# A change to a kernel

A Trainium2 kernel in Tile. Each change is traced through the code before it is run; then its result is given, and at the end why.

## The inputs

From the reference program:

~~~python
D_MODEL = 1024
BATCH = 1
SEQ = 512
DEPTH = 2
N_A_LAYERS = DEPTH // 2
N_B_LAYERS = DEPTH - N_A_LAYERS
LRU_WIDTH = D_MODEL * 3 // 2
LRU_BLOCKS = 16
LRU_BLOCK_W = LRU_WIDTH // LRU_BLOCKS
CONV_WIDTH = 4
LRU_C = 8.0
N_Q_HEADS = 16
N_KV_HEADS = 2
GROUP = N_Q_HEADS // N_KV_HEADS
HEAD_DIM = 64
ATT_WIDTH = N_Q_HEADS * HEAD_DIM
WINDOW = 128
BLOCK = 128
EPS = 1e-6
DEPTH_2 = 1
H_NSA = 4
H_DIL = 6
H_SB = 6
DIL_PAIRS = ((128, 1), (512, 4), (2048, 16))
N_DIL_GROUPS = len(DIL_PAIRS)
H_PER_DIL = H_DIL // N_DIL_GROUPS
CMP_LEN = 32
CMP_STRIDE = 16
CMP_HIDDEN = 128
SEL_BLOCK = 64
SEL_TOPK = 16
WIN_NSA = 512
Q_BLOCK = 128
D_FF = 4 * D_MODEL
N_SOFTMAX_HEADS = H_NSA + H_DIL
RMS_EPS = 1e-6
NEG_INF = -1e30
FORCE_BONUS = 1e4
NSA_Q_W = H_NSA * HEAD_DIM
NSA_KV_W = 6 * HEAD_DIM
NSA_GATE_W = 3 * H_NSA
DIL_W = 3 * H_DIL * HEAD_DIM
SB_W = 3 * H_SB * HEAD_DIM
D_PROJ = NSA_Q_W + NSA_KV_W + NSA_GATE_W + DIL_W + SB_W
D_CAT = (H_NSA + H_PER_DIL + H_SB) * HEAD_DIM
def setup_inputs(seed=0):
    out = dict(first_inputs(seed))
    for name, value in second_inputs(seed + 1).items():
        if name != "x":
            out[name + "_2"] = value
    return out
def setup_inputs(seed=0):
    import zlib
    import numpy as np
    out = dict(_drawn_inputs(seed))
    spreads = {}
    factors = {'a_norm_g': 4.885,
     'a_gate_r_b': 8.0,
     'a_gate_i_b': 8.0,
     'kv_norm_g': 8.0,
     'k_norm_g': 8.0,
     'b_norm_g': 8.0,
     'q_norm_g': 8.0,
     'sinks': 27.627,
     'norm_mix_2': 18.774,
     'norm_mlp_2': 27.88,
     'qk_gain_nsa_2': 40.587,
     'qk_gain_dil_2': 53.004,
     'cmp_pe_2': 24.816}
    for name, (base, spread) in spreads.items():
        noise = np.random.default_rng([zlib.crc32(name.encode()), seed]).standard_normal(out[name].shape)
        drawn = base * np.exp(spread * noise) if base else spread * noise
        out[name] = jnp.asarray(drawn.astype(out[name].dtype))
    for name, factor in factors.items():
        out[name] = (out[name] * factor).astype(out[name].dtype)
    return out
~~~

## The kernel

This version passes the check below. Parts that the changes do not touch are left out, as marked.

~~~python
from contextlib import ExitStack
from itertools import cycle
import numpy as np
import concourse.bass as bass
import concourse.tile as tile
from concourse import mybir
F32 = mybir.dt.float32
F32R = mybir.dt.float32r
I32 = mybir.dt.int32
AF = mybir.ActivationFunctionType
OP = mybir.AluOpType
AX = mybir.AxisListType
P = 128
S = 512
D = 1024
KT = D // P
NB = S // P
EPS = 1e-6
FAR = 1e32
BIG = 3e38
SL_B = [float(np.float32(2.0 ** (-8.0 * (h + 1) / 16))) for h in range(16)]
SL_2 = [float(np.float32(2.0 ** (-8.0 * (i + 1) / 10))) for i in range(10)]
SL_DIL = SL_2[:6]
SL_NSA = SL_2[6:]
LN2_HI = 0.693359375
LN2_LO = -2.12194440e-4
ORDER = mybir.DependencyInfo(mybir.DependencyClass.NoSync, mybir.DependencyReason.DATA)
HI = 0
POOL_FROM = (0, 0)
YS = 4
PQ = (4, 4)
OF = (True, True)
Q = [0.5, 0.5, 1.0, 0.3]
ORDER_C = ["nq", "nk", "ss1", "svs", "d0", "dvs", "d1", "d2", "ss2", "out1"]
RL, HB, WD, ZB, SP_ = 3, 14, 8, 8, 12
POOL_S = [(), (), (), (0, 1, 2, 3)]
POOL_D = [(1, 3), (1, 3), (1, 3), (1, 3)]
NI = 0
WB = 6
A8, C4, RW, PB, YB = 4, 5, 5, 6, 3
R = [1.0, 6.0, 0.713, 4.0, 4.0, 6.0, 4.0, 2.0, 2.4, 4.0, 2.0, 4.0]
class Program:
    def __init__(self, ctx, tc, d):
        self.ctx, self.tc, self.nc, self.d = ctx, tc, tc.nc, d
        pool = lambda name, bufs: ctx.enter_context(tc.tile_pool(name=name, bufs=bufs))
        self.const = pool("const", 1)
        self.xp = pool("xres", 1)
        self.xh = pool("xhl", 2)
        self.wr = pool("wraw", 2)
        self.ws = pool("wsplit", WB)
        self.sm = pool("small", 40)
        self.psum = ctx.enter_context(tc.tile_pool(name="psum", bufs=1, space=bass.MemoryType.PSUM))
        self.flip = 0
        self.q = ""
        self.role = {}
    def phase(self, name, **roles):
        ph = ExitStack()
        self.tp = ph.enter_context(self.tc.tile_pool(name=name, bufs=1))
        self.roles(**roles)
        return ph
    def roles(self, **roles):
        for k, v in roles.items():
            self.role[k] = self.role[v] if v in self.role else cycle(v)
    def ps(self, role):
        if role in "so":
            role += self.q
        tag = "b" + next(self.role[role])
        return self.psum.tile([P, 512], F32, name="ps_" + role[0], tag=tag, bufs=1)
    def small(self, n, name="c"):
        if name in ("nry", "r64", "rh"):
            return self.sm.tile([P, 8], F32, name=name, tag=name, bufs=2)[:, :n]
        if name in ("cms", "cry", "crt"):
            return self.sm.tile([P, 8], F32, name=name, tag=name, bufs=1)[:, :n]
        if name[:2] in ("ms", "hr", "nr", "nv"):
            return self.sm.tile([P, 32], F32, name=name, tag="sd", bufs=6)[:, :n]
        w = 8 if n <= 8 else 32
        return self.sm.tile([P, w], F32, name=name, tag=f"s{w}", bufs=30 if w == 8 else 4)[:, :n]
    def tmp(self, shape, tag, bufs, dt=F32, name=None):
        return self.tp.tile(shape, dt, name=name or tag, tag=tag, bufs=bufs)
    def nat(self, shape=(P, 512), dt=F32):
        return self.tmp(list(shape), "nat", self.nats, dt)
    def evac(self, out, in_):
        self.flip ^= 1
        if self.flip:
            self.nc.scalar.activation(out, in_, AF.Copy)
        else:
            self.nc.vector.tensor_copy(out, in_)
    def split(self, hi, lo, src, pool=False):
        self.nc.scalar.activation(hi, src, AF.Copy)
        self.low(lo, src, hi, pool)
    def low(self, lo, src, hi, pool):
        eng = self.nc.gpsimd if pool else self.nc.vector
        eng.tensor_tensor(lo, src, hi.bitcast(F32), OP.subtract)
    def rsqrt(self, v, n, name="rs"):
        nc = self.nc
        y = self.small(n, name + "y")
        t = self.small(n, name + "t")
        nc.vector.tensor_scalar(y.bitcast(I32), v.bitcast(I32), -0.5, 1597463007.0, OP.mult, OP.add)
        for _ in range(3):
            nc.vector.scalar_tensor_tensor(t, y, -0.5, y, OP.mult, OP.mult)
            nc.vector.tensor_tensor(t, t, v, OP.mult)
            nc.vector.scalar_tensor_tensor(y, t, 1.5, y, OP.add, OP.mult)
        return y
    def wchunk(self, src, n, kper, per, gains=None):
        nc = self.nc
        raw = self.wr.tile([P, 1024], F32, name="raw", tag="raw")
        nc.sync.dma_start(raw[:, :kper * n], src)
        out = []
        for k0 in range(0, kper, per):
            ks = range(k0, min(k0 + per, kper))
            m = len(ks) * n
            hi = self.ws.tile([P, 512], F32R, name="whi", tag="whi")[:, :m]
            lo = self.ws.tile([P, 512], F32R, name="wlo", tag="wlo")[:, :m]
            src_ = raw[:, k0 * n:k0 * n + m]
            nc.scalar.activation(hi, src_, AF.Copy)
            self.low(lo, src_, hi, self.pool_low)
            out.append((ks, hi.rearrange("p (k n) -> p k n", n=n), lo.rearrange("p (k n) -> p k n", n=n)))
        return out
    def linear(self, src, kt, n, xs, token_major, banks, kper=2):
        nc = self.nc
        nb = NB if token_major else n // P
        for c in range(kt // kper):
            for ks, hi, lo in self.wchunk(src[c], n, kper, 2 if n <= 256 else 1):
                for b in range(nb):
                    if c == 0 and ks[0] == 0:
                        banks.append(self.ps("d"))
                    for j in range(len(ks)):
                        k = c * kper + ks[j]
# ... lines 129 to 131 left out
                        if token_major:
                            out = banks[b][:, :n]
                            nc.tensor.matmul(out, lhsT=xhi[:, m], rhs=hi[:, j], start=first, stop=False)
                            nc.tensor.matmul(out, lhsT=xhi[:, m], rhs=lo[:, j], start=False, stop=False)
                            nc.tensor.matmul(out, lhsT=xlo[:, m], rhs=hi[:, j], start=False, stop=last)
# ... lines 137 to 141 left out
    def linear2(self, src, xs, outs, cls=False):
        nc = self.nc
        banks = []
        for c in range(2):
            for ks, hi, lo in self.wchunk(src[c], 256, 4, 2):
                for b in range(NB):
# ... lines 148 to 151 left out
                    for j in range(2):
                        k = 4 * c + ks[j]
                        xhi, xlo = xs(k)
                        for i, (a_, b_) in enumerate(((xhi, hi), (xhi, lo), (xlo, hi))):
                            mm = nc.tensor.matmul(out, lhsT=a_[:, t], rhs=b_[:, j], start=k == 0 and i == 0 and b % 2 == 0,
                                                  stop=k == KT - 1 and i == 2 and b % 2 == 1)
                            if k == 0 and i == 0:
                                if b % 2 == 0:
                                    opener = mm.ins
                                else:
                                    self.tc.add_manual_dep(mm.ins, opener.name, ORDER, reason="opens the bank")
                    yield
        outs += [banks[b // 2][:, b % 2 * 256:b % 2 * 256 + 256] for b in range(NB)]
    def run(self, *gens):
        for _ in self.mix(*gens):
            pass
# ... lines 168 to 180 left out
    def setup(self):
        nc, d, const = self.nc, self.d, self.const
        t = lambda name, shape, dt=F32: const.tile(shape, dt, name=name)
        self.x = [self.xp.tile([P, S], F32, name=f"x{k}") for k in range(KT)]
        self.gains = t("gains", [P, 5, KT])
        self.ident = t("ident", [P, P])
        self.apar = t("apar", [P, 8, 12])
        self.ones = t("ones", [P, 1])
        self.fac = t("fac", [P, 32])
        nc.scalar.dma_start(self.gains, d["gains"])
        nc.vector.memset(self.ones, 1.0)
        self.load_x = True
    def warm(self):
        nc = self.nc
        z = self.tmp([P, 512], "tmp", 6)
        nc.vector.memset(z, 0.0)
        ps = self.ps("d")
        for i in range(4):
            nc.tensor.matmul(ps, lhsT=z[:, :P], rhs=z, start=i == 0, stop=i == 3)
    def prep(self, gain):
        self.x2 = [None, None]
        self.ready = {}
        self.x_gain = gain
    def early(self, n):
        for k in range(n):
            self.xs(k)
            yield
    def xs(self, k):
        nc = self.nc
        if k not in self.ready:
            if self.x2[k // 4] is None:
                self.x2[k // 4] = self.xh.tile([P, 4, 2, S], F32R, name="xhl", tag="xhl")
# ... lines 213 to 222 left out
        return self.ready[k]
    def stats(self, bank, sq_tile, rows=True, cls=False):
        nc = self.nc
        acc = []
# ... lines 227 to 257 left out
    def add_residual(self, banks, m0):
        for j, b in enumerate(banks):
            self.nc.vector.tensor_tensor(self.x[m0 + j], b, self.x[m0 + j], OP.add)
    def lam_const(self):
# ... lines 262 to 264 left out
        c = lambda name: self.const.tile([P, n], F32, name=name)
        z, q, r, p, w, u = (c(f"lam{i}") for i in range(6))
        qi = self.const.tile([P, n], I32, name="lamqi")
# ... lines 268 to 300 left out
    def layer_a(self):
        nc, d = self.nc, self.d
        self.pool_low = False
        with self.phase("a", d="012345", t="67"):
# ... lines 305 to 336 left out
            def gate(g):
                gt = []
                yield from self.linear(d["a_w_in"][2 * g + 1], KT, 384, self.xs, False, gt)
                out = []
                for j in range(3):
                    gn = tmp()
                    nc.vector.tensor_tensor(gn, gt[j], self.rb, OP.mult)
                    gg = t("gg", 6)
                    nc.scalar.activation(gg, gn, AF.Tanh, scale=0.5)
                    nc.vector.scalar_tensor_tensor(gg, gg, 1.0, gn, OP.add, OP.mult)
                    out.append(gg)
                st[g].append(out)
            def recur(g):
# ... lines 350 to 376 left out
                if g == 3:
                    y.append(self.xh.tile([P, 4, 2, S], F32R, name="y3", tag="xhl"))
# ... lines 379 to 394 left out
            for m in range(2):
# ... lines 396 to 399 left out
                self.add_residual(out, 4 * m)
    def head_norm(self, raws, heads, fac=None, off=0):
        nc = self.nc
        n = heads * 64
        ms = self.small(NB * heads, "ms")
        for t in range(NB):
            sq = self.tmp([P, 256], "sq", 2)
            nc.gpsimd.tensor_tensor(sq[:, :n], raws[t][:, :n], raws[t][:, :n], OP.mult)
            nc.vector.tensor_reduce(ms[:, t * heads:(t + 1) * heads],
                                    sq[:, :n].rearrange("p (h e) -> p h e", h=heads), AX.X, OP.add)
# ... lines 410 to 417 left out
        for t in range(NB):
            r = raws[t][:, :n].rearrange("p (h e) -> p h e", h=heads)
            nc.vector.tensor_tensor(r, r, y[:, t * heads:(t + 1) * heads].unsqueeze(2).to_broadcast([P, heads, 64]), OP.mult)
    def urgent(self):
        return self.tc.high_priority(HI)
    def take(self, banks, n):
        out = []
        with self.urgent():
            for t in range(NB):
                r = self.tmp([P, 256], "raw", self.raws) if n <= 256 else self.nat()
                self.evac(r[:, :n], banks[t][:, :n])
                out.append(r)
        return out
    def flip_in(self, src, n, role="t"):
        ps = self.ps(role)
        for i in range(n):
            self.nc.tensor.transpose(ps[:, i * P:(i + 1) * P], src(i), self.ident)
        return ps
    def stack(self, src, heads, dst, ts):
        src = src.rearrange("p (h e) -> p h e", h=heads)
        for h0 in range(0, heads, 4):
            s = self.tmp([P, 4, 2, 64], self.stk, self.stks, F32R, "stk")
            self.split(s[:, :, 0], s[:, :, 1], src[:, h0:h0 + 4], True)
            yield
            ps = self.flip_in(lambda i: s[:, i].rearrange("p c e -> p (c e)").bitcast(F32), 4)
            self.evac(dst[:, h0:h0 + 4, ts], ps.rearrange("p (h t) -> p h t", h=4))
        yield
    def double(self, src, heads, dst, ts):
        nc = self.nc
        s = self.tmp([P, heads, 2, 2, 64], self.stk, self.stks, F32R, "stk")
        v = src.unsqueeze(2).to_broadcast([P, heads, 2, 64])
        self.split(s[:, :, 0], s[:, :, 1], v)
        yield
        ps = self.flip_in(lambda i: s[:, i // 2, i % 2].rearrange("p u e -> p (u e)").bitcast(F32), 2 * heads)
        self.evac(dst[:, :, :, ts], ps[:, :2 * heads * P].rearrange("p (h c t) -> p h c t", h=heads, c=2))
        yield
    def softmax(self, p, sc, tab, slope, neg, den):
        nc = self.nc
        nc.vector.tensor_tensor_reduce(p, sc, tab, slope, BIG, OP.add, OP.min, neg)
        nc.scalar.activation(p, p, AF.Exp, bias=neg, scale=-1.0, accum_out=den)
    def acc(self, group, out, lhsT, rhs, last=False):
        mm = self.nc.tensor.matmul(out, lhsT=lhsT, rhs=rhs, start=not group, stop=last)
        for m in group if last else group[:1]:
            self.tc.add_manual_dep(mm.ins, m.name, ORDER, reason="one group per bank")
        group.append(mm.ins)
    def ptile(self):
        return self.tmp([P, self.pw], "p" + self.q, self.pbs if not self.q else PQ[int(self.q) - 1])
    def turned2(self, blocks):
        n = len(blocks) * P
        ps = self.flip_in(lambda i: blocks[i], len(blocks), "s")
        hi, lo = self.tmp([P, 512], "pt", 4, F32R, "pth"), self.tmp([P, 512], "pt", 4, F32R, "ptl")
        self.split(hi[:, :n], lo[:, :n], ps[:, :n])
        return hi, lo
    def vsplit(self, dst, src, heads, scale):
        v = src.rearrange("p (h e) -> p h e", h=heads)
        self.nc.scalar.activation(dst[:, :, 0:64], v, AF.Copy, scale=scale)
        self.nc.vector.scalar_tensor_tensor(dst[:, :, 64:128], v, scale, dst[:, :, 0:64].bitcast(F32), OP.mult, OP.subtract)
    def fold(self, out, o, n, j):
        if n == 512:
            for c in (0, 256):
                self.fold(out[:, c:c + 256], o[:, c:c + 256], 256, j)
            return
        a_, b_ = slice(64 * j, 64 * j + 64), slice(64 - 64 * j, 128 - 64 * j)
        t = self.tmp([P, 256], "fold", 2)
        tv = t if len(o.shape) == 2 else t.rearrange("p (a q) -> p a q", a=o.shape[1])
        ov = out if len(o.shape) == 2 else out.rearrange("p (a q) -> p a q", a=o.shape[1])
        self.nc.scalar.activation(tv[a_], o[b_], AF.Copy)
        self.nc.vector.tensor_tensor(ov[a_], o[a_], tv[a_], OP.add)
    def pipeline(self, units, old_first=False):
        depth = max(len(u) for u in units)
        for i in range(len(units) + depth - 1):
            for j in range(depth)[::-1] if old_first else range(depth):
                if 0 <= i - j < len(units) and j < len(units[i - j]):
                    units[i - j][j]()
            yield
    @staticmethod
    def idle(n):
        for _ in range(n):
            yield
    @staticmethod
    def seq(*gs):
        for g in gs:
            yield from g
    def layer_b(self):
        nc, d = self.nc, self.d
        self.pool_low, self.nats, self.pbs, self.stks, self.raws, self.pw, self.stk = True, 1, 5, 3, 8, 528, "stk"
        with self.phase("b", d="01", s="234", t="5", o="67"):
            one = lambda name, shape, dt=F32: self.tmp(shape, name, 1, dt)
# ... lines 506 to 509 left out
            def consts():
                yield from self.idle(3)
                nc.sync.dma_start(self.rows, d["rows"].partition_broadcast(P))
                nc.sync.dma_start(self.fac, d["fac"])
                nc.sync.dma_start(near, d["near"])
                yield from self.idle(6)
                nc.vector.tensor_scalar(nsink, self.rows[:, 512:528], -1.0, None, OP.mult)
                nc.vector.tensor_tensor(gqk, self.rows[:, 0:64], self.rows[:, 64:128], OP.mult)
                yield from self.idle(5)
                nc.vector.tensor_scalar(self.rb, self.rb, 0.5, None, OP.mult)
# ... lines 520 to 524 left out
            def q_chunk(c, half):
                banks = []
                yield from self.linear2(d["b_w_q"][2 * c + half], self.xs, banks)
                if half == 0:
                    q[c] = big("q").rearrange("p a b s -> p (a b) s")
                raws = self.take(banks, 256)
                banks.clear()
                yield
                self.head_norm(raws, 4, self.fac[:, 8 * c + 4 * half:8 * c + 4 * half + 4])
                yield
                for t in range(NB):
                    yield from self.stack(raws[t], 4, q[c][:, 4 * half:4 * half + 4], slice(t * P, (t + 1) * P))
            def kv_chunk():
                banks = []
                x2, done = [big("xk0"), big("xk1")], {}
                def xk(k):
                    t = x2[k // 4]
                    if k not in done:
                        done[k] = t[:, k % 4, 0], t[:, k % 4, 1]
                        g = self.gains[:, 1, k:k + 1]
                        nc.scalar.activation(done[k][0], self.x[k], AF.Copy, scale=g)
                        nc.vector.scalar_tensor_tensor(done[k][1], self.x[k], g, done[k][0].bitcast(F32), OP.mult, OP.subtract)
                    return done[k]
                yield from self.linear2(d["w_kv"], xk, banks)
                raws = self.take(banks, 256)
                banks.clear()
                x2.clear()
                done.clear()
                yield
                for t in range(NB):
                    self.vsplit(vx[:, t], raws[t][:, 128:256], 2, self.rstd[:, t:t + 1])
                self.head_norm(raws, 2)
                yield
                for t in range(NB):
                    r = raws[t][:, :P].rearrange("p (h e) -> p h e", h=2)
                    nc.vector.tensor_tensor(r, r, gqk.unsqueeze(1).to_broadcast([P, 2, 64]), OP.mult)
                    yield from self.double(r, 2, kt, slice(t * P, (t + 1) * P))
# ... lines 562 to 575 left out
            def attend(c):
                y[c] = big("y")
                units = []
                for hp in range(4):
                    ctx = {}
                    for b in range(NB):
                        units.append(unit(c, hp, b, ctx))
                yield from self.pipeline(units)
            def unit(c, hp, b, ctx):
                nk = 2 if b else 1
                n = nk * P
                u = {}
                def s1():
                    sc = self.ps("s")
                    p = u["p"] = self.ptile().rearrange("p (j n) -> p j n", j=2)
                    g = 8 * c + 2 * hp
                    den, neg = self.small(2, "den"), self.small(2, "neg")
                    nc.gpsimd.tensor_copy(p[:, :, n], nsink[:, g:g + 2])
                    for j in range(2):
                        h = 2 * hp + j
                        out = sc[:, j * 256:j * 256 + n]
                        for i in range(2):
                            nc.tensor.matmul(out, lhsT=q[c][:, h, b * P:(b + 1) * P],
                                             rhs=kt[:, c, i, (b + 1 - nk) * P:(b + 1) * P], start=i == 0, stop=i == 1)
                    for j in range(2):
                        h = 2 * hp + j
                        out = sc[:, j * 256:j * 256 + n]
                        nc.vector.tensor_tensor_reduce(p[:, j, :n], out, near[:, 256 - n:], SL_B[8 * c + h], nsink[:, g + j:g + j + 1],
                                                       OP.add, OP.min, neg[:, j:j + 1])
                        nc.scalar.activation(p[:, j, :n + 1], p[:, j, :n + 1], AF.Exp, bias=neg[:, j:j + 1], scale=-1.0,
                                             accum_out=den[:, j:j + 1])
                    u["den"] = den
                def s1b():
                    p, den = u["p"], u["den"]
                    nc.vector.reciprocal(den, den)
                    if c == 1 and (hp, b) >= POOL_FROM:
                        nc.gpsimd.tensor_tensor(p[:, :, :n], p[:, :, :n], den.unsqueeze(2).to_broadcast([P, 2, n]), OP.mult)
                        return
                    for j in range(2):
                        nc.vector.tensor_scalar(p[:, j, :n], p[:, j, :n], den[:, j:j + 1], None, OP.mult)
                def s2():
                    u["pt"] = self.turned2([u["p"][:, j, i * P:(i + 1) * P] for i in range(nk) for j in range(2)])
                def s3():
                    if b % 2 == 0:
                        ctx["o"] = self.ps("o")
                    o = ctx["o"]
                    out = o[:, (b % 2) * 256:(b % 2) * 256 + 256]
                    for i in range(nk):
                        for e in range(2):
                            nc.tensor.matmul(out, lhsT=vx[:, b + 1 - nk + i, c], rhs=u["pt"][e][:, i * 256:(i + 1) * 256],
                                             start=i == 0 and e == 0, stop=i == nk - 1 and e == 1)
                    if b % 2 == 0:
                        return
                    ov = o.rearrange("p (b j q) -> p b j q", b=2, j=2)
                    if b == 1:
                        ctx["y"] = self.tmp([P, S], "ys", YS)
                    half = ctx["y"][:, (b // 2) * 256:(b // 2) * 256 + 256]
                    for j in range(2):
                        self.fold(half, ov[:, :, j], 256, j)
                def s4():
                    if b == NB - 1 and (c, hp) in ready:
                        finish()
                    elif b == NB - 1:
                        late[c, hp] = finish
                def finish():
                    g = gate[c, hp]
                    nc.vector.tensor_tensor(g, g, ctx["y"], OP.mult)
                    self.split(y[c][:, hp, 0], y[c][:, hp, 1], g, True)
                return [s1, s1b, s2, s3, s4]
            ys = lambda k: (y[k // 4][:, k % 4, 0], y[k // 4][:, k % 4, 1])
            outs = [[] for _ in range(4)]
# ... lines 647 to 652 left out
            self.run(self.head(kv, 17), (self.head(qs[0][0], 2), R[0]))
            rest = self.seq(qs[0][0], kv, qs[0][1], self.mix(attend(0), (self.seq(qs[1][0], qs[1][1]), R[2])), attend(1))
            self.run(self.seq(self.head(qs[0][1], 17), self.head(qs[1][0], 17), self.head(qs[1][1], 17)),
                     (rest, R[1]))
            self.run(self.seq(gs[0][0], gs[0][1], gs[1][0], gs[1][1], self.switch("01234567"), self.head(lin[0], 4), self.head(lin[1], 4)), (rest, R[3]))
            for j in range(4):
                if j == 2:
                    self.prep(self.gains[:, 3])
                self.run(lin[j], (self.early(4) if j > 1 else self.idle(0), 1.0))
                self.add_residual(outs[j], 2 * j)
    def switch(self, order):
        self.roles(d=order)
        return
        yield
    @staticmethod
    def head(gen, n):
        for _ in range(n):
            try:
                next(gen)
            except StopIteration:
                return
            yield
    def mixers(self):
        nc, d = self.nc, self.d
        self.pool_low, self.nats, self.pbs, self.stks, self.raws, self.pw, self.stk = True, 3, PB, 3, RW, 512, "nat"
        with self.phase("c", d="01", s="234", t="5", o="67"):
            t = lambda name, shape, dt=F32: self.tmp(shape, name, 1, dt)
            a8 = lambda name, shape, dt=F32R: self.tmp(shape, "a8", A8, dt, name)
            c4 = lambda name, shape, dt=F32R, tag="c4": self.tmp(shape, tag, 2 if tag == "cat" else C4, dt, name)
            tiny = lambda shape: self.tmp(shape, "tiny", 4)
            qkt = lambda name: a8(name, [P, 2, 2, S])
            cons = t("cons", [P, 1798])
            scanm, tri = cons[:, 1024:1536], cons[:, 1536:1664]
            ctab = cons[:, 1664:1792].rearrange("p (b n) -> p b n", b=NB)
            bsel, hsel = cons[:, 1792:1796], cons[:, 1796:1798]
            gk = t("gk", [P, 4, 64])
            pe = t("pe", [P, 2, 16])
            w2 = t("w2", [P, 2, 64])
            g12 = t("g12", [P, NB, 12])
            kc = t("kc", [P, 2, 32], F32R)
            vc = t("vc", [P, P])
            tk, vst, cat = {}, {}, {}
            first = a8("sqk", [P, 2, 2, S])
            win2 = self.tmp([P, 1032], "wct", 1, name="win").rearrange("p (c n) -> p c n", c=2)
            win = [win2[:, c] for c in range(2)]
            def consts():
                yield from self.idle(2)
                rows = self.ptile()
                nc.sync.dma_start(rows, d["rows"][:512].partition_broadcast(P))
# ... lines 702 to 711 left out
            def stick_chunk(p):
                banks = []
                yield from self.linear(d["w_sqk"][p], KT, 256, self.xs, False, banks, kper=4)
                dst = tk["s", p] = qkt("sqk") if p else first
                for i in range(2):
                    r = self.nat()
                    nc.vector.tensor_tensor(r, banks[i], self.rb, OP.mult)
                    self.split(dst[:, i, 0], dst[:, i, 1], r, True)
                    yield
            def raw_chunk():
                banks = []
                yield from self.linear(d["w_g1"], KT, 396, self.xs, True, banks)
                vst[0] = c4("vst", [P, NB, 2, P])
                vst["d0"] = c4("vd0", [P, NB, 2, P])
                raws = []
                for b in range(NB):
                    self.vsplit(vst[0][:, b], banks[b][:, P:256], 2, self.rstd[:, b:b + 1])
                    raws.append(tiny([P, P]))
                    nc.scalar.activation(raws[b], banks[b][:, :P], AF.Copy, scale=self.rstd[:, b:b + 1])
                    nc.scalar.activation(g12[:, b], banks[b][:, 384:396], AF.Tanh, scale=self.rh[:, b:b + 1])
                    self.vsplit(vst["d0"][:, b], banks[b][:, 256:384], 2, self.rstd[:, b:b + 1])
# ... lines 733 to 735 left out
                for b in range(NB):
                    ps = self.flip_in(lambda i: raws[b], 1)
                    for c in range(2):
                        o0 = 1 + b * P
# ... lines 740 to 743 left out
            def v_chunk(g, dsts, off=0):
                banks = []
                yield from self.linear2(d["w_g"][g], self.xs, banks, cls=off > 0)
                tiles = dsts()
                for b in range(NB):
                    for i in range(2):
                        self.vsplit(tiles[i][:, b], banks[b][:, i * P:i * P + P], 2, self.rstd[:, off + b:off + b + 1])
                    yield
            def stick_v():
                for i in (1, 2):
                    vst[i] = c4("vst", [P, NB, 2, P])
                return vst[1], vst[2]
            def dil_v():
                for i in ("d1", "d2"):
                    vst[i] = c4("vd", [P, NB, 2, P])
                return vst["d1"], vst["d2"]
            def q_chunk():
                banks = []
                yield from self.linear2(d["w_g"][0], self.xs, banks)
                tk["nq"] = a8("nq", [P, 4, S])
                raws = self.take(banks, 256)
                banks.clear()
                yield
                self.head_norm(raws, 4, self.fac[:, 16:20])
                yield
                for b in range(NB):
                    yield from self.stack(raws[b], 4, tk["nq"], slice(b * P, (b + 1) * P))
            def k_chunk():
                banks = []
                yield from self.linear2(d["w_g"][1], self.xs, banks)
                tk["nk"] = qkt("nk")
                vst["n"] = c4("vn", [P, NB, 2, P])
                raws = self.take(banks, 128)
                for b in range(NB):
                    self.vsplit(vst["n"][:, b], banks[b][:, 128:256], 2, self.rstd[:, b:b + 1])
                banks.clear()
                yield
                self.head_norm(raws, 2)
                yield
                for b in range(NB):
                    kv = raws[b][:, :P].rearrange("p (h e) -> p h e", h=2)
                    nc.vector.tensor_tensor(kv, kv, gk[:, 0:2], OP.mult)
                    yield from self.double(kv, 2, tk["nk"], slice(b * P, (b + 1) * P))
            def dil_chunk(g, name, gains, fac, off):
                banks = []
                yield from self.linear2(d["w_g"][g], self.xs, banks, cls=off > 0)
                raws = self.take(banks, 256)
                banks.clear()
                yield
                self.head_norm(raws, 4, fac, off)
                yield
                dst = tk[name] = qkt(name)
                for b in range(NB):
                    if gains:
                        v = raws[b][:, 256 - 64 * gains:].rearrange("p (h e) -> p h e", e=64)
                        nc.vector.tensor_tensor(v, v, gk[:, 3].unsqueeze(1).to_broadcast([P, gains, 64]), OP.mult)
                    ps = self.flip_in(lambda i: raws[b][:, i * P:(i + 1) * P], 2)
                    ts = slice(b * P, (b + 1) * P)
                    self.split(dst[:, :, 0, ts], dst[:, :, 1, ts], ps[:, :256].rearrange("p (i t) -> p i t", i=2))
                    yield
            def scores(out, q, k, rows, qs, ks):
                for i, (a_, b_) in enumerate(((0, 0), (0, 1), (1, 0))):
                    nc.tensor.matmul(out, lhsT=q[rows, a_, qs], rhs=k[rows, b_, ks], start=i == 0, stop=i == 2)
            def stick(p):
                ctx = {}
                return [stick_unit(p, j, bp, ctx) for j in range(2) for bp in range(2)]
            def stick_unit(pr, j, bp, ctx):
                rows = slice(64 * j, 64 * j + 64)
                u = {"p": [], "pt": []}
                def s1(k):
                    def f():
                        b = 2 * bp + k
                        n = (b + 1) * P
                        sc = self.ps("s")
                        qk = tk["s", pr]
                        scores(sc[:, :n], qk[:, 0], qk[:, 1], rows, slice(b * P, n), slice(0, n))
                        beta, fail = self.ptile(), self.ptile()
                        nc.scalar.activation(fail[:, :n], sc[:, :n], AF.Sigmoid, scale=-0.125)
                        nc.scalar.activation(beta[:, :n], sc[:, :n], AF.Sigmoid, scale=0.125)
                        nc.gpsimd.tensor_tensor(beta[:, b * P:n], beta[:, b * P:n], tri, OP.mult)
                        nc.vector.tensor_tensor_scan(fail[:, :n][:, ::-1], fail[:, :n][:, ::-1],
                                                     scanm[:, 512 - n:][:, ::-1], 1.0, OP.mult, OP.max)
                        nc.vector.tensor_tensor(beta[:, :n - 1], beta[:, :n - 1], fail[:, 1:n], OP.mult)
                        u["p"].append(beta)
                    return f
                def s2():
                    blk = lambda k, i: u["p"][k][:, i * P:(i + 1) * P]
                    for i0 in range(0, 2 * bp + 2, 2):
                        ii = [i for i in (i0, i0 + 1) if i <= 2 * bp + 1]
                        u["pt"].append(self.turned2([blk(k, i) for i in ii for k in range(2) if k or i <= 2 * bp]))
                def s3():
                    if bp == 0:
                        ctx["o", j], ctx["g", j] = self.ps("o"), []
                    o, group = ctx["o", j], ctx["g", j]
                    c0 = 256 * bp
                    for i in range(2 * bp + 2):
                        pt = u["pt"][i // 2]
                        w, out = (256, o[:, c0:c0 + 256]) if i <= 2 * bp else (P, o[:, c0 + P:c0 + 256])
                        at = i % 2 * 256
                        for e in range(2):
                            self.acc(group, out, vst[pr][:, i, j], pt[e][:, at:at + w], bp == 1 and i == 3 and e == 1)
                    if bp == 1:
                        if j == 0:
                            ctx["y"] = self.tmp([P, S], "y", YB)
                        self.fold(ctx["y"], o, 512, j)
                        if j == 1:
                            tk["y", pr] = ctx["y"]
                return [s1(0), s1(1), s2, s3]
            def compress():
                for c in range(2):
                    ww = self.ptile()[:, :512].rearrange("p (l n) -> p l n", n=32)
                    wx = a8("wx", [P, 2048])[:, :1024].rearrange("p (l e n) -> p l e n", e=2, n=32)
                    nc.gpsimd.memset(ww[:, :, 31:32], 0.0)
                    wv = win[c][:, 1:513].rearrange("p (m s) -> p s m", s=16)
                    for i in range(2):
                        nc.vector.tensor_tensor(ww[:, 8 * i:8 * i + 8, :31], wv[:, 0::2, i:i + 31],
                                                pe[:, c, 8 * i:8 * i + 8].unsqueeze(2).to_broadcast([P, 8, 31]), OP.add)
                    self.split(wx[:, :, 0], wx[:, :, 1], ww)
                    yield
                    hid = self.ps("k")
                    for part in range(4):
                        raw1 = self.nat()
                        both = c4("w1", [P, 4, 2, P], tag="cat")
                        nc.sync.dma_start(raw1, d["cmp_w1"][c, part])
                        r1 = raw1.rearrange("p (l n) -> p l n", n=P)
                        self.split(both[:, :, 0], both[:, :, 1], r1, True)
                        for j in range(4):
                            l = part * 4 + j
                            nc.tensor.matmul(hid[:64, :256], lhsT=wx[:, l].rearrange("p e n -> p (e n)"),
                                             rhs=both[:, j].rearrange("p e n -> p (e n)"), start=l == 0, stop=l == 15)
                        yield
                    h, u, h4 = tiny([P, 32]), tiny([P, 32]), tiny([P, 4, 32])
                    hc, hs = tiny([P, P]), tiny([P, P])
                    nc.scalar.activation(hc[:64], hid[:64, :P], AF.Copy)
                    nc.vector.tensor_tensor(hs[:64], hid[:64, P:256], hc[:64], OP.add)
                    ps = self.ps("k")
                    nc.tensor.transpose(ps[:, :64], hs[:64], self.ident[:64, :64])
                    nc.scalar.activation(h, ps[:, 0:32], AF.Copy)
                    nc.vector.tensor_tensor(h, ps[:, 32:64], h, OP.add)
                    nc.vector.tensor_tensor(u, h, h, OP.mult)
                    nc.vector.tensor_scalar(u, u, 0.044715, 1.0, OP.mult, OP.add)
                    nc.vector.tensor_tensor(u, u, h, OP.mult)
                    nc.scalar.activation(u, u, AF.Tanh, scale=0.7978845608028654)
                    nc.vector.scalar_tensor_tensor(u, u, 1.0, h, OP.add, OP.mult)
                    nc.vector.tensor_scalar(h4, u.unsqueeze(1).to_broadcast([P, 4, 32]), 0.5, None, OP.mult)
                    ps = self.ps("k")
                    nc.tensor.matmul(ps[:, 0:64], lhsT=h4.rearrange("p a n -> p (a n)"), rhs=w2[:, c], start=True, stop=True)
                    if c == 1:
                        nc.vector.tensor_copy(vc[:, 0:64], ps[:, 0:64])
                        yield
                        return
                    kv = tiny([P, 64])
                    nc.vector.tensor_copy(kv, ps[:, 0:64])
                    sq = tiny([P, 64])
                    ms = self.small(1, "cms")
                    nc.scalar.activation(sq, kv, AF.Square, accum_out=ms)
                    nc.vector.tensor_scalar(ms, ms, 1.0 / 64, EPS, OP.mult, OP.add)
                    r = self.rsqrt(ms, 1, "cr")
                    kn = tiny([P, 64])
                    nc.vector.scalar_tensor_tensor(kn, kv, r, gk[:, 2], OP.mult, OP.mult)
                    s = [self.tmp([P, 2, 64], "tiny", 4, F32R, "kn") for _ in range(2)]
                    self.split(s[0], s[1], kn.unsqueeze(1).to_broadcast([P, 2, 64]), True)
                    pt = self.flip_in(lambda i: s[i].rearrange("p u e -> p (u e)").bitcast(F32), 2, "k")
                    self.evac(kc, pt[:, :256].rearrange("p (c t) -> p c t", c=2)[:, :, 0:32])
                    yield
            def cmp_unit(b):
                u = {}
                b4 = lambda v: v.unsqueeze(2).to_broadcast([P, 4, 32])
                def s1():
                    sc = self.ps("s")
                    for h in range(4):
                        for i in range(2):
                            nc.tensor.matmul(sc[:, 32 * h:32 * h + 32], lhsT=tk["nq"][:, h, b * P:(b + 1) * P], rhs=kc[:, i],
                                             start=i == 0, stop=i == 1)
                    s = u["s"] = tiny([P, 4, 32])
                    ng, dn, cf = self.small(4, "cng"), self.small(4, "cdn"), self.small(4, "ccf")
                    nc.vector.tensor_tensor(s, sc[:, :P].rearrange("p (h n) -> p h n", h=4),
                                            ctab[:, b].unsqueeze(1).to_broadcast([P, 4, 32]), OP.add)
                    nc.vector.tensor_tensor(s, s, b4(self.fac[:, 28:32]), OP.mult)
                    nc.vector.tensor_reduce(ng, s, AX.X, OP.min)
                    nc.vector.tensor_scalar(ng, ng, 1e29, None, OP.min)
                    nc.vector.tensor_tensor(s, s, b4(ng), OP.subtract)
                    nc.scalar.activation(s, s, AF.Exp, scale=-1.0)
                    nc.vector.tensor_reduce(dn, s, AX.X, OP.add)
                    nc.vector.tensor_scalar(dn, dn, 1e-30, None, OP.max)
                    nc.vector.reciprocal(cf, dn)
                    nc.vector.tensor_tensor(cf, cf, g12[:, b].rearrange("p (h c) -> p h c", h=4)[:, :, 0], OP.mult)
                    nc.vector.tensor_tensor(s, s, b4(cf), OP.mult)
                def s2():
                    ps = self.flip_in(lambda i: u["s"].rearrange("p h n -> p (h n)"), 1, "s")
                    nc.vector.tensor_tensor(ct[0][:, b], ps[:, :P].unsqueeze(1).to_broadcast([P, 2, P]),
                                            hsel.unsqueeze(2).to_broadcast([P, 2, P]), OP.mult)
                return [s1, s2]
            def nsa(pr):
                ctx = {}
                return [nsa_unit(pr, b, r, ctx) for b in range(NB) for r in range(2)]
            def nsa_unit(pr, b, r, ctx):
                n = (b + 1) * P
                u = {"p": [], "pt": []}
                def s1():
                    den, neg = self.small(2, "den"), self.small(2, "neg")
                    scs = [self.ps("s") for _ in range(2)]
                    for j in range(2):
                        for i in range(2):
                            nc.tensor.matmul(scs[j][:, :n], lhsT=tk["nq"][:, 2 * pr + j, b * P:n], rhs=tk["nk"][:, r, i, :n],
                                             start=i == 0, stop=i == 1)
                    for j in range(2):
                        p = self.ptile()
                        self.softmax(p[:, :n], scs[j][:, :n], cons[:, 512 - n:512], SL_NSA[2 * pr + j], neg[:, j:j + 1], den[:, j:j + 1])
                        u["p"].append(p)
                    u["den"] = den
                def s2():
                    den = u["den"]
                    nc.vector.reciprocal(den, den)
                    c = 6 * pr + 1 + r
                    nc.vector.tensor_tensor(den, den, g12[:, b, c:c + 4:3], OP.mult)
                    for j in range(2):
                        p = u["p"][j]
                        nc.gpsimd.tensor_tensor(p[:, :n], p[:, :n], den[:, j:j + 1].to_broadcast([P, n]), OP.mult)
                def s3():
                    for i0 in range(0, b + 1, 2):
                        u["pt"].append(self.turned2([u["p"][j][:, i * P:(i + 1) * P] for i in range(i0, min(i0 + 2, b + 1)) for j in range(2)]))
# ... lines 966 to 989 left out
            def dil_head(h, ctx):
                rows = slice(64 * h, 64 * h + 64)
                p0, p12 = [], []
                st = {}
                def near(bp):
                    def f():
                        if bp == 0:
# ... lines 997 to 1013 left out
                    def f():
                        sc = self.ps("s")
                        p = self.ptile()
                        for c in range(4):
                            s = slice(c * P, (c + 1) * P)
                            scores(sc[:, s], tk["dq"][:, g], tk["dk"][:, g], rows, s, s)
                        for c in range(4):
                            s = slice(c * P, (c + 1) * P)
                            at = slice(4 * g + c, 4 * g + c + 1)
                            self.softmax(p[:, s], sc[:, s], cons[:, 768 + P * g:896 + P * g], SL_DIL[2 + 2 * g + h],
                                         st["n1"][:, at], st["d1"][:, at])
                        p12.append(p)
# ... lines 1026 to 1080 left out
                def diag(b):
                    return p0[b // 2][:, b % 2 * 256 + (P if b else 0):][:, :P]
                def prev(b):
                    return p0[b // 2][:, b % 2 * 256:b % 2 * 256 + P]
# ... lines 1085 to 1155 left out
            def nsa_all():
                self.roles(s1="23")
                ct.append(self.tmp([P, 1032], "wct", 1, name="ct")[:, :1024].rearrange("p (b j q) -> p b j q", b=NB, j=2))
                un = nsa(0)
                return self.pipeline(un[:2] + [cmp_unit(b) for b in range(NB)] + un[2:] + nsa(1), OF[0])
# ... lines 1161 to 1164 left out
            def out1():
                late.append(self.xh.tile([P, 4, 2, S], F32R, name="late", tag="xhl"))
                put(0, 0)
                put(1, 1)
                for j in range(4):
                    yield from self.out_part(d["w_out_2"][j][0:2], 4, ys, j)
# ... lines 1171 to 1212 left out
    def out_part(self, src, kt, xs, j):
        banks = []
        yield from self.linear(src, kt, 256, xs, False, banks)
        self.add_residual(banks, 2 * j)
        yield
    def mlp(self):
        nc, d = self.nc, self.d
        self.pool_low = False
        half = lambda n: slice(256 * n, 256 * n + 256)
        with self.phase("m", d="0123", t="7", e="4567"):
# ... lines 1223 to 1227 left out
            def up(g):
                banks = []
                yield from self.linear(d["w_up"][g], KT, 512, self.xs, False, banks)
                for j in range(4):
                    r = t("relu", RL)
                    hs[g, j] = t("hs", HB)
                    nc.scalar.activation(r, banks[j], AF.Relu)
                    nc.vector.scalar_tensor_tensor(hs[g, j], banks[j], 0.0, r, OP.max, OP.mult)
            def turned(n, h):
                ps = self.ps("d")
                for j in range(4):
                    nc.tensor.transpose(ps[:, j * P:(j + 1) * P], self.x[4 * h + j][:, n * P:(n + 1) * P], self.ident)
                return ps
            def down(c):
# ... lines 1242 to 1259 left out
                for n, (s, m, fs, fm) in enumerate(steps):
                    bank = [self.ps("e") for _ in range(2)]
                    ops = []
                    for p in range(4):
# ... lines 1264 to 1269 left out
                        wh, wl = (self.ws.tile([P, 512], F32R, name=n_, tag=n_) for n_ in ("whi", "wlo"))
# ... lines 1271 to 1283 left out
            def product(bank, ops, p, i):
                for k, (x_, y_) in enumerate(ops[0]):
                    nc.tensor.matmul(bank, lhsT=x_[:, i * P:(i + 1) * P], rhs=y_, start=p == 0 and k == 0, stop=p == 3 and k == 2)
# ... lines 1287 to 1294 left out
                def finish(acc, part, tok, col, more=None):
                    r = r2[:, 2 * tok + i:2 * tok + i + 1]
                    v(acc, acc, part, OP.add)
                    nc.vector.scalar_tensor_tensor(acc, acc, r, turned(2 * tok + i, col), OP.mult, OP.add)
                    if more is not None:
                        nc.vector.scalar_tensor_tensor(acc, more, r, acc, OP.mult, OP.add)
                    nc.sync.dma_start(d["out"][2 * tok + i][:, col], acc)
# ... lines 1302 to 1329 left out
def program(tc, d):
    with ExitStack() as ctx:
        p = Program(ctx, tc, d)
        p.setup()
        p.layer_a()
        p.layer_b()
        p.mixers()
        p.mlp()
def wide(w, groups, kper=2):
    kt = w.shape[0] // P
    out = []
    for cols in groups:
        g = w[:, cols].reshape(kt // kper, kper, P, len(cols)).transpose(0, 2, 1, 3)
        out.append(g.reshape(kt // kper, P, kper * len(cols)))
    return np.ascontiguousarray(np.stack(out))
# ... lines 1345 to 1378 left out
    stk = lambda j: r(st + P * j, st + P * j + P)
# ... lines 1380 to 1417 left out
def build(d):
    import concourse.bacc as bacc
    nc = bacc.Bacc("TRN2", target_bir_lowering=False, num_devices=1)
    aps = {n: nc.dram_tensor(n, a.shape, mybir.dt.from_np(a.dtype), kind="ExternalInput").ap() for n, a in d.items()}
    aps["out"] = nc.dram_tensor("out", (NB, P, 2, 512), F32, kind="ExternalOutput").ap()
    with tile.TileContext(nc, schedule_with_timeline_sim=True) as tc:
        program(tc, aps)
    return nc
def kernel(**inputs):
    from concourse.bass_utils import run_bass_kernel_spmd
    d = arrange({k: np.asarray(v) for k, v in inputs.items()})
    nc = build(d)
    res = run_bass_kernel_spmd(nc, [d], core_ids=[0])
    out = res.results[0]["out"]
    return np.ascontiguousarray(out.reshape(1, S, D))
~~~

## The check

Each version is built for the chip and then run in the instruction-level simulator with its race detector on. The run must end, and the outputs must be finite and agree with the reference within bounds. A version can fail by a data race, a semaphore race, a deadlock, NaN or inf, wrong values, a read of memory that it has not written, or a refusal by the build. The simulator fills memory that was never written with NaN and refuses most reads of bytes that still belong to an earlier tile. Tile gives a tile its slot at its first write; tiles of one tag take their slots in the order in which the code first writes them, while other ready work may be reordered; a deadlock over slots is found when the kernel is built.

## Change 1, to the kernel above

~~~diff
--- before.py
+++ after.py
@@ -29,6 +29,8 @@
 POOL_FROM = (0, 0)
 YS = 4
 PQ = (4, 4)
+PT = (4, 4, 2)
+NAT = 2
 OF = (True, True)
 Q = [0.5, 0.5, 1.0, 0.3]
 ORDER_C = ["nq", "nk", "ss1", "svs", "d0", "dvs", "d1", "d2", "ss2", "out1"]
@@ -37,7 +39,7 @@
 POOL_D = [(1, 3), (1, 3), (1, 3), (1, 3)]
 NI = 0
 WB = 6
-A8, C4, RW, PB, YB = 4, 5, 5, 6, 3
+A8, C4, RW, PB, YB = 4, 5, 4, 6, 3
 R = [1.0, 6.0, 0.713, 4.0, 4.0, 6.0, 4.0, 2.0, 2.4, 4.0, 2.0, 4.0]
 class Program:
     def __init__(self, ctx, tc, d):
@@ -465,7 +467,7 @@
     def turned2(self, blocks):
         n = len(blocks) * P
         ps = self.flip_in(lambda i: blocks[i], len(blocks), "s")
-        hi, lo = self.tmp([P, 512], "pt", 4, F32R, "pth"), self.tmp([P, 512], "pt", 4, F32R, "ptl")
+        hi, lo = (self.tmp([P, 512], "pt" + self.q, PT[int(self.q or 0)], F32R, n_) for n_ in ("pth", "ptl"))
         self.split(hi[:, :n], lo[:, :n], ps[:, :n])
         return hi, lo
     def vsplit(self, dst, src, heads, scale):
@@ -674,7 +676,7 @@
             yield
     def mixers(self):
         nc, d = self.nc, self.d
-        self.pool_low, self.nats, self.pbs, self.stks, self.raws, self.pw, self.stk = True, 3, PB, 3, RW, 512, "nat"
+        self.pool_low, self.nats, self.pbs, self.stks, self.raws, self.pw, self.stk = True, NAT, PB, NAT, RW, 512, "nat"
         with self.phase("c", d="01", s="234", t="5", o="67"):
             t = lambda name, shape, dt=F32: self.tmp(shape, name, 1, dt)
             a8 = lambda name, shape, dt=F32R: self.tmp(shape, "a8", A8, dt, name)
@@ -826,17 +828,19 @@
                         nc.vector.tensor_tensor(beta[:, :n - 1], beta[:, :n - 1], fail[:, 1:n], OP.mult)
                         u["p"].append(beta)
                     return f
+                def turn(i0):
+                    blk = lambda k, i: u["p"][k][:, i * P:(i + 1) * P]
+                    u["pt"].append(self.turned2([blk(k, i) for i in (i0, i0 + 1) for k in range(2) if k or i <= 2 * bp]))
                 def s2():
-                    blk = lambda k, i: u["p"][k][:, i * P:(i + 1) * P]
-                    for i0 in range(0, 2 * bp + 2, 2):
-                        ii = [i for i in (i0, i0 + 1) if i <= 2 * bp + 1]
-                        u["pt"].append(self.turned2([blk(k, i) for i in ii for k in range(2) if k or i <= 2 * bp]))
+                    turn(0)
                 def s3():
                     if bp == 0:
                         ctx["o", j], ctx["g", j] = self.ps("o"), []
                     o, group = ctx["o", j], ctx["g", j]
                     c0 = 256 * bp
                     for i in range(2 * bp + 2):
+                        if i == 2:
+                            turn(2)
                         pt = u["pt"][i // 2]
                         w, out = (256, o[:, c0:c0 + 256]) if i <= 2 * bp else (P, o[:, c0 + P:c0 + 256])
                         at = i % 2 * 256
~~~

### Trace

1. The hunks in order.
 - Constants: `PT = (4, 4, 2)` and `NAT = 2` are new names.
 - `RW` goes 5 to 4, which is the `raw` tag's `bufs` in phase c.
 - `turned2`: the tag `pt` becomes `"pt" + self.q` with `PT[int(self.q or 0)]` slots, [P, 512] F32R, 2 KiB per partition each.
 - `mixers`: `nats` and `stks` go 3 to 2, both on tag `nat`.
 - `stick_unit`: `s2` keeps only the turn of blocks 0 and 1. `s3` turns blocks 2 and 3 when `i == 2`. This touches the `s` banks, the `pt` tag and the life of the `ptile` tiles in `u["p"]`.

2. Constants and names. `PT` and `NAT` are module globals defined before `Program`. `int("" or 0)` is 0, and `int("1")`, `int("2")` index within three entries. The generator unpacks to two tiles, hi then lo. Operands, dtypes and engines in `split` are unchanged, so legality closes here.

3. `RW` 4. `take` creates one raw per `t in range(NB)`, four in all. Can one chunk block itself? `q_chunk`, `k_chunk` and `dil_chunk` each hold exactly four, finish them in `stack`, `double` or `flip_in`, and take no fifth. A second chunk's `take` waits with its `d` banks "01" held. Of the banks, the first chunk then needs only the `t` bank "5", so the held `d` banks do not stop it. Closed by `role="t"` in `flip_in`.

4. `NAT` 2. The printed users are `r = self.nat()` in `stick_chunk` (dead after `split`), `raw1` in `compress` (dead after `split`), and `s` in `stack` and `double` (dead after the transposes). Each holds one slot at a time and needs no second one to release it. `[P, 4, 2, 64]` and `[P, 2, 2, 2, 64]` are both 512 elements, so the slot size is unchanged. No printed user needs three live.

5. `turned2` in layer b. If `self.q` is empty there, the tag is `pt` with 4 slots, as before. `__init__` sets `self.q` to the empty string; any later setting of `self.q` is in left-out lines.

6. Space in phase c. Savings are one `nat` (2,048 bytes) and one `raw` (1,024 bytes), 3,072 per partition. Growth is `pt1` at 4 × 2,048 plus `pt2` at 2 × 2,048, 12,288 bytes if plain `pt` is still used in that phase, against the old 8,192 in total. The net is +9,216, or +1,024 if plain `pt` is not used. The full total cannot be formed, because tiles in `dil` and `near` are left out. This stays an open risk of a build refusal.

7. `nsa` on `pt1`. `s3` for b = 3 makes `i0 = 0, 2`: two calls, four tiles, equal to 4 slots. The call `self.pipeline(..., OF[0])` is old-first, so an older unit's later stage is issued before a younger unit's `s3`. For b = 0 or 1 it needs two. The count fits; the body of the consuming stage is partly left out.

8. Values in `stick_unit`. Does the moved turn give the same blocks? For bp = 1, `turn(0)` gives (0,0), (1,0), (0,1), (1,1). `turn(2)` gives blk(0,2), blk(1,2) for i = 2 and only blk(1,3) for i = 3, since `i <= 2 * bp` fails for k = 0. At i = 3, `at = 256`, `w = P`, reading columns 256:384, which is the third block. `u["pt"][1]` is appended before `pt = u["pt"][i // 2]` reads it at i = 2. For bp = 0 the loop ends at i = 1, so no second turn is made. The values are identical.

9. `pt` slots in the new `s3`. With 2 slots, turn(2) reuses the slots of turn(0), whose readers are the four `self.acc` matmuls of i = 0 and 1, earlier in the code. The closing matmul's manual dependencies point at earlier group members, so they form no cycle. This is plainly what makes two slots enough for a stick unit, and it points to stick running with `q = "2"`, since `PT[0]` stays 4.

10. Life of the `ptile` tiles. Before, both betas of a unit died in `s2`. Now, for bp = 1, turn(2) reads `u["p"]` in `s3`, a whole stage later. `ptile` gives `PB` = 6 slots with an empty `q`, and `PQ` = 4 with `q` of "1" or "2". `PQ` is not changed.

11. Count with old-first order: s3(i-3), s2(i-2), s1(1)(i-1), s1(0)(i).
 - Before, step 3 has s2(U1) free U1's betas. s1(1)(U2) then holds one beta plus fail and beta, 3; s1(0)(U3) holds 2 + 2 = 4. Four slots fit exactly.
 - After, U1 (bp = 1) keeps two betas past s2. s1(1)(U2) has 2 + 1 + 2 = 5 live, and s1(0)(U3) has 2 + 2 + 2 = 6. With 6 slots it fits exactly; with 4 the fifth tile finds none.

12. Can reordering free a slot in the 4-slot case? U1's betas are freed only by turn(2) in s3(U1), issued in step 4. It needs a bank from `self.ps("s")`, role "s" + q. Ahead of it in code order stand the `sc` of s1(1)(U2) and of s1(0)(U3). U2's `sc` cannot be released: `beta[:, :n]` is written by a Sigmoid reading `sc`, and that beta has no slot. `fail` took the fourth slot and is held until `beta * fail`. `nsa_all` puts "23" on role `s1`; the roles for "2" are left out. With one or two banks for the other branch, turn(2) falls on a bank whose earlier tile is a waiting `sc`. Bank waits for beta's slot, the slot waits for turn(2), turn(2) waits for the bank: a cycle. With three free banks turn(2) could go ahead.

13. Count with empty `q` and young-first order. In step 4 U1 holds 2, U2 holds 2, U3 holds 1, and s1(1)(U3) wants 2: seven against 6. Here s2(U2) needs no `p` slot, takes the third of banks "234" and two of the four `pt` slots, and frees U2's two betas. Other ready work may be reordered, so this case does not lock.

14. `dil` on `pt1`. One `turned2` needs two tiles, and `pt1` has 4 slots. Several calls ahead of their matmuls would make later ones wait for matmuls that need no new `pt` tile. `pv0` and `pv12` are left out, so no more can be settled.

15. Weighing. No data race or stale read appears: every moved read keeps its tile alive through Tile's release. The riskiest change is the longer life of beta against `PQ = (4, 4)`, a slot cycle if stick units run in a branch with four `p` slots, which the choice of `PT[2] = 2` suggests. With stick on the empty `q`, six slots suffice and the version would pass. The space growth of up to 9 KiB ranks next. The forecast is a deadlock over slots found when the kernel is built, with substantial uncertainty because the branch assignment is not printed.

Verdict before the run: it deadlocks (chance of passing: 42 in 100).

### Result

The version deadlocked.

~~~text
DeadlockException: Deadlock detected!
Tile ps_s_5530 (needed by I-5531, InstMatmult from kernel.py::808) is waiting for a slot of tag 'b4' of pool 'psum' (bufs=1); all of that tag's slots are held by ps_s_5519.
Tile p2_5523 (needed by I-5526, InstActivation from kernel.py::824) is waiting for a slot of tag 'p2' (without tag= or offset=, a tile's tag is its name) of pool 'c' (bufs=4); all of that tag's slots are held by p2_5393, p2_5459, p2_5470, p2_5524.
Tile pick_7966 (needed by I-7967, InstDMACopy from kernel.py::1133) is waiting for a slot of tag 'wct' of pool 'c' (bufs=1); all of that tag's slots are held by ct_6273.
Tile ps_o_6669 (needed by I-6670, InstMatmult from kernel.py::461) is waiting for a slot of tag 'b6' of pool 'psum' (bufs=1); all of that tag's slots are held by ps_o_6364.
Tile ps_t_7279 (needed by I-7280, InstMatmult from kernel.py::436) is waiting for a slot of tag 'b5' of pool 'psum' (bufs=1); all of that tag's slots are held by ps_t_7221.
Tile ps_s_6698 (needed by I-6700, InstMatmult from kernel.py::952) is waiting for a slot of tag 'b2' of pool 'psum' (bufs=1); all of that tag's slots are held by ps_s_6676.
Tile ps_s_6699 (needed by I-6702, InstMatmult from kernel.py::952) is waiting for a slot of tag 'b3' of pool 'psum' (bufs=1); all of that tag's slots are held by ps_s_6685.
Tile pth_6681 (needed by I-6683, InstActivation from kernel.py::91) is waiting for a slot of tag 'pt1' of pool 'c' (bufs=4); all of that tag's slots are held by pth_6634, pth_6641, ptl_6635, ptl_6642.
Tile dn_7219 (needed by I-7224, InstActivation from kernel.py::91) is waiting for a slot of tag 'a8' of pool 'c' (bufs=4); all of that tag's slots are held by nk_6029, nq_5579, sqk_4967, sqk_6318.
Tile vd_7422 (needed by I-7424, InstActivation from kernel.py::475) is waiting for a slot of tag 'c4' of pool 'c' (bufs=5); all of that tag's slots are held by vd0_5265, vn_6030, vst_5264, vst_6537, vst_6538.
[cut]
~~~

## Trying a fix

Steps 10 to 12 found this. Beta p2_5523 finds four `p2` slots held, one by its own fail p2_5524, while ps_s_5530 waits for `b4` behind ps_s_5519. A repair must let betas die before the next unit's `s1(1)`; fusing `s2` into `s3` keeps both `PQ` and `PT[2]`.

~~~diff
--- before.py
+++ after.py
@@ -832,6 +832,4 @@
                     blk = lambda k, i: u["p"][k][:, i * P:(i + 1) * P]
                     u["pt"].append(self.turned2([blk(k, i) for i in (i0, i0 + 1) for k in range(2) if k or i <= 2 * bp]))
-                def s2():
-                    turn(0)
                 def s3():
                     if bp == 0:
@@ -840,6 +838,6 @@
                     c0 = 256 * bp
                     for i in range(2 * bp + 2):
-                        if i == 2:
-                            turn(2)
+                        if i % 2 == 0:
+                            turn(i)
                         pt = u["pt"][i // 2]
                         w, out = (256, o[:, c0:c0 + 256]) if i <= 2 * bp else (P, o[:, c0 + P:c0 + 256])
@@ -853,5 +851,5 @@
                         if j == 1:
                             tk["y", pr] = ctx["y"]
-                return [s1(0), s1(1), s2, s3]
+                return [lambda: None, s1(0), s1(1), s3]
             def compress():
                 for c in range(2):
~~~

With old-first order, `s3` now frees both betas before `s1(1)` brings the count to three and `s1(0)` to four, which fits `PQ`. Each pair of turned tiles is read before the next pair is made, so two `pt2` slots serve. The empty first stage keeps `s3` at its old step. No space is added. Remaining risks are the unprinted space total and scores issued one step later. Chance of passing: 72 in 100.

The patched version passed the check.

The run confirms that the fused stage fits `PQ = (4, 4)` and `PT[2] = 2`, and that space suffices; the patched version was not run on a chip. The patch cures the fault. It gives up the overlap of `turn(0)` one stage before its matmuls. "A repair must let betas die" is too strong: more `p2` slots, if space allowed, would be another place. Old-first order and any need for the empty first stage are guesses at left-out lines.

## Why change 1 failed

The rule is that a tile of a tag waits while every slot is held, and a slot comes free only after the holder's last use; it is Tile's, and the message shows the tiles that wait and those that hold the slots. It becomes a deadlock when that last use itself waits behind the waiting tile. Before change 1, `s2` made both turns of the older unit ahead of the younger unit's `s1(1)` in old-first order, which kept the peak at 2 + 2 = 4. After it, the older unit's two betas, the younger unit's first beta and its `fail` fill the four slots. The second beta waits, so its scores keep `b4`; the next scores wait for that bank, and `turn(2)`, which would free the older betas, comes behind them. The message lists no wait of `turn(2)`; its place follows from the code order.

On a chip. The build stops while the instructions are being ordered, so no program exists and nothing reaches a chip.

The trace in hindsight. Steps 11 and 12 decided it, and they hold. Steps 9 and 12 guessed from `PT[2] = 2` and `s1="23"` that stick runs with `q` "2" and few banks; tags `p2` and `b4` in the message settle it. Steps 5, 7 and 14 rest partly on left-out lines. The space doubt of step 6 is settled: the patched version keeps `PT`, `NAT` and `RW` and passes. Step 13, stick on an empty `q`, is not run.

To carry over. When a change moves the last read of a pooled tile to a later pipeline stage, recount the live tiles of that tag stage by stage against its slots, and check whether the releasing use needs a bank or another slot that is itself held up by the tile that waits.
